# Adaptive-norm transformer layer with two feed-forward blocks and a two-part mixer

A Trainium2 kernel in Tile, and a series of changes to it. Each change is traced through the code, then its result is given.

The kernel runs a modulated feed-forward block, an attention and mLSTM mixer, and a second modulated feed-forward block over 256 tokens of width 2048, keeping the residual in `res`. Weights arrive by DMA, most projection weights through `load_w`, most operands are divided into a high and a low F32R part, and `mm3` adds three TensorE products into PSUM. A Python generator, the ada queue, computes the shift, scale and gate vectors, except the first shift and scale, in small steps; `pump` takes some steps between matmul units, and `need(n)` runs the queue until n parts are done. Each `out_proj` multiplies its PSUM result by the single tile `gate` and adds it to `res`, and `boundary` applies the layer norm and writes the next `xT`. Tile derives semaphores and slot waits from the traced order of reads and writes, while `manual_schedule` fixes the Vector order inside `boundary` and `to_out`.

## The inputs

The reference program's inputs, by name, type and shape:

~~~text
x: float32 [1, 256, 2048]
c: float32 [1, 2048]
w_ada: float32 [1, 2048, 18432]
b_ada: float32 [1, 18432]
ffn1_w_in: float32 [1, 2048, 11264]
ffn1_w_out: float32 [1, 5632, 2048]
ln1_g: float32 [1, 2048]
ln1_b: float32 [1, 2048]
w_in: float32 [1, 2048, 6160]
fox_f_bias: float32 [1, 8]
mlstm_conv_w: float32 [1, 4, 1024]
mlstm_conv_b: float32 [1, 1024]
mlstm_i_bias: float32 [1, 4]
mlstm_f_bias: float32 [1, 4]
mlstm_norm_g: float32 [1, 1024]
w_out: float32 [1, 2048, 2048]
ln2_g: float32 [1, 2048]
ln2_b: float32 [1, 2048]
ffn2_w_in: float32 [1, 2048, 11264]
ffn2_w_out: float32 [1, 5632, 2048]
ln3_g: float32 [1, 2048]
ln3_b: float32 [1, 2048]
~~~

## The kernel

This version passes the check below. Parts that the changes do not touch are left out, as marked.

~~~python
from contextlib import ExitStack
import concourse.bass as bass
import concourse.tile as tile
from concourse import mybir
from concourse._compat import with_exitstack
F32 = mybir.dt.float32
F32R = mybir.dt.float32r
AF = mybir.ActivationFunctionType
ALU = mybir.AluOpType
AX = mybir.AxisListType
PSUM = bass.MemoryType.PSUM
P = 128
T = 256
D = 2048
KD = D // P
DFF = 5632
KF = DFF // P
ALPHA = 2.0 ** 0.25
EPS = 1e-5
NFH = 8
NMH = 4
MV = 256
C_FQ, C_FK, C_FV = 0, 1024, 2048
C_MQ, C_MK, C_MV, C_MO = 3080, 3592, 4104, 5136
QK_SCALE = 128.0 ** -0.5
NEG = -1.0e30
class Rows:
    def __init__(self, sizes, tile_of):
        self.parts = []
        for i, n in enumerate(sizes):
            first = sum(sizes[:i])
            self.parts.append((first, first + n, tile_of(i, n)))
    def __getitem__(self, key):
        p, k, t = key
        a, b = (k.start, k.stop) if isinstance(k, slice) else (k, k + 1)
        first, tile_ = next((f, x) for f, e, x in self.parts if f <= a and b <= e)
        return tile_[p, slice(a - first, b - first) if isinstance(k, slice) else k - first, t]
# ... lines 38 to 45 left out
):
    nc = tc.nc
    V, S, G_, PE, SP = nc.vector, nc.scalar, nc.gpsimd, nc.tensor, nc.sync
    cst = ctx.enter_context(tc.tile_pool(name="cst", bufs=1))
    wp = ctx.enter_context(tc.tile_pool(name="wp", bufs=1))
    def gap(pool, nbytes, name):
        pool.tile([P, nbytes // 4], F32, tag=name, name=name)
    wp.tile([P, 4, 520], F32, tag="raw", bufs=3, name="raw_place")
    gap(wp, 320, "gap_hi")
    wp.tile([P, 1024], F32R, tag="hi", bufs=6, name="hi_place")
    wp.tile([P, 10], F32, tag="sums", bufs=4, name="sums_place")
    wp.tile([P, 2, 3], F32, tag="nm", bufs=4, name="nm_place")
    wp.tile([P, 1024], F32R, tag="lo", bufs=6, name="lo_place")
    ap = ctx.enter_context(tc.tile_pool(name="ap", bufs=1))
    sm = ctx.enter_context(tc.tile_pool(name="sm", bufs=2))
    pm = ctx.enter_context(tc.tile_pool(name="pm", bufs=5, space=PSUM))
    pa = ctx.enter_context(tc.tile_pool(name="pa", bufs=3, space=PSUM))
    def mm_tile(name):
        return pm.tile([P, 512], F32, tag="mm", name=name)
    def aux_tile(name):
        return pa.tile([P, 512], F32, tag="aux", name=name)
    ident = cst.tile([P, P], F32, name="ident")
# ... lines 68 to 70 left out
    tri = ap.tile([P, 2 * P], F32, tag="ahi", name="tri")
# ... lines 72 to 74 left out
    trir = cst.tile([P, 2 * P], F32R, name="trir")
# ... lines 76 to 78 left out
    crow = ap.tile([KD, P], F32, tag="alo", name="crow")
    SP.dma_start(crow, c[0].rearrange("(k p) -> k p", p=P))
    res = cst.tile([P, 2, D], F32, name="res")
    for a in range(2):
        SP.dma_start(res[:, a, :], x[0, a * P:(a + 1) * P, :])
    csil = cst.tile([P, KD], F32, name="csil")
    cps = aux_tile("cps")
    PE.transpose(cps[:, :KD], crow, ident[:KD, :KD])
    S.activation(csil, cps[:, :KD], AF.Silu)
    bcol = cst.tile([P, 9, KD], F32, name="bcol")
    mhalf = cst.tile([P, 8], F32, name="mhalf")
    G_.memset(mhalf, -0.5)
    def load_bcol():
        brow = ap.tile([72, 2, P], F32, tag="ahi", name="brow")
        SP.dma_start(brow, b_ada[0].rearrange("(h r p) -> r h p", h=2, p=P))
        bps = aux_tile("bps")
        for i in range(2):
            PE.transpose(bps[:, i * 72:(i + 1) * 72], brow[:, i, :], ident[:72, :72])
        V.tensor_copy(bcol.rearrange("p v k -> p (v k)"), bps[:, :144])
        for v in (1, 4, 7):
            V.tensor_scalar_add(bcol[:, v, :], bcol[:, v, :], 1.0)
    gbias = cst.tile([P, 16], F32, name="gbias")
    hcol = cst.tile([P, 8, 6], F32, name="hcol")
    def load_mixer_smalls():
        hrow = ap.tile([6, 1024], F32, tag="acc", name="hrow")
# ... lines 104 to 114 left out
    def split(src, hi, lo):
        S.copy(hi, src)
        V.tensor_tensor(out=lo, in0=src, in1=hi.bitcast(F32), op=ALU.subtract)
    scsh = cst.tile([P, 9, KD], F32, name="scsh")
    gate = cst.tile([P, D], F32, name="gate")
    def pair_cols(v, j):
        return w_ada[0, :, v * D:(v + 2) * D].rearrange("k (v n) -> k v n", v=2)[:, :, j * 512:(j + 1) * 512]
    def ada_acc(acc, raw, k):
        if k == 0:
            V.tensor_scalar_mul(acc, raw, csil[:, k:k + 1])
        else:
            V.scalar_tensor_tensor(out=acc, in0=raw, scalar=csil[:, k:k + 1], in1=acc,
                                   op0=ALU.mult, op1=ALU.add)
    def ada_split(acc, tag):
        ahi = ap.tile([P, 512], F32R, tag="ahi", name=f"ahi{tag}")
        alo = ap.tile([P, 512], F32R, tag="alo", name=f"alo{tag}")
        split(acc, ahi, alo)
        return ahi, alo
    def ada_sum(parts, tag):
        bc = aux_tile(f"bc{tag}")
        for i in range(2):
            PE.matmul(bc, onesr, parts[i], start=i == 0, stop=i == 1)
        return bc
    def ada_pair(v, js):
        for j in js:
            src = pair_cols(v, j)
            acc = ap.tile([P, 2, 512], F32, tag="acc", name=f"acc{v}_{j}")
            for k in range(KD):
                raw = ap.tile([P, 2, 512], F32, tag="araw", bufs=2, name=f"ar{v}_{j}_{k}")
                SP.dma_start(raw, src[k * P:(k + 1) * P])
                ada_acc(acc, raw, k)
                yield
            for i in range(2):
                parts = ada_split(acc[:, i, :], f"{v}_{j}_{i}")
                for _ in range(2):
                    yield PAUSE
                bc = ada_sum(parts, f"{v}_{j}_{i}")
                dg = ap.tile([P, 4, P], F32, tag="alo", name=f"dg{v}_{j}_{i}")
# ... lines 153 to 157 left out
    def ada_gate(v, s):
        for j in range(2):
            c0 = v * D + j * 1024
            acc = ap.tile([P, 1024], F32, tag="acc", name=f"acc{v}_{j}")
            for k in range(KD):
                raw = ap.tile([P, 1024], F32, tag="araw", bufs=2, name=f"ar{v}_{j}_{k}")
                SP.dma_start(raw, w_ada[0, k * P:(k + 1) * P, c0:c0 + 1024])
                ada_acc(acc, raw, k)
                yield
            G_.dma_start(gate[:, j * 1024:(j + 1) * 1024], b_ada[0:1, c0:c0 + 1024].to_broadcast([P, 1024]))
            for i in range(2):
                parts = ada_split(acc[:, i * 512:(i + 1) * 512], f"{v}_{j}_{i}")
                for _ in range(2):
                    yield PAUSE
                bc = ada_sum(parts, f"{v}_{j}_{i}")
                gs = gate[:, j * 1024 + i * 512:j * 1024 + (i + 1) * 512]
# ... lines 174 to 177 left out
    PAUSE = 1
    def ada_queue(*parts):
        def gen():
            for p in parts:
                yield from p
                parts_done[0] += 1
                yield PAUSE
        ada_left["g"] = gen()
    parts_done = [0]
    owed = [0]
    def pump(n):
        owed[0] += n
        while owed[0] >= 1:
            if next(ada_left["g"], 0) is PAUSE:
                break
            owed[0] -= 1
    def need(n):
        while parts_done[0] < n and next(ada_left["g"], 0) != 0:
            owed[0] = 0
    def inv_root(dst, vv):
        G_.tensor_tensor(out=dst, in0=vv, in1=mhalf[:, :vv.shape[-1]], op=ALU.pow)
    def together(*gens):
        gens = list(gens)
        while gens:
            gens = [g for g in gens if next(g, 0) is None]
    def row_std(mv, rs, st, tag):
        V.bn_aggr(mv, st)
        yield
        V.tensor_scalar_add(mv[:, 1:2], mv[:, 1:2], EPS)
        yield
        inv_root(rs, mv[:, 1:2])
        yield
    def small(n, tag, name):
        return (wp if tag == "sums" else sm).tile([P, n], F32, tag=tag, bufs=4, name=name)
    def stat_tile(tag):
        return sm.tile([P, 4, 6], F32, tag="st", bufs=6, name=f"st_{tag}")
    seq = [0]
    def ntag():
        seq[0] += 1
        return str(seq[0])
    def modulate_both(v, j, rs, xT):
        xf = npool.tile([P, 4, T], F32, tag="xf", name=f"xf{ntag()}")
        n = xf.rearrange("p k t -> p (k t)").rearrange("p (a n) -> p a n", a=2)
        for a in range(2):
            S.activation(n[:, a, :], res[:, a, j * 512:(j + 1) * 512], AF.Identity, bias=rs[a][:, 1:2],
                         scale=rs[a][:, 0:1])
        yield
        tps = [aux_tile(f"tp{ntag()}") for _ in range(2)]
        for q in range(4):
            for a in range(2):
                PE.transpose(tps[q // 2][:, (2 * (q % 2) + a) * P:(2 * (q % 2) + a + 1) * P],
                             n[:, a, q * P:(q + 1) * P], ident)
        yield
        for q in range(4):
            k = 4 * j + q
            S.activation(xf[:, q, :], tps[q // 2][:, (q % 2) * T:(q % 2 + 1) * T], AF.Identity,
                         bias=scsh[:, v, k:k + 1], scale=scsh[:, v + 1, k:k + 1])
            hi, lo = (x[:, k, :] for x in xT)
            S.copy(hi, xf[:, q, :])
            yield
            V.tensor_tensor(out=lo, in0=xf[:, q, :], in1=hi.bitcast(F32), op=ALU.subtract)
            yield
    def modulate_tile(v, a, k0, nk, rs, xT, xs=None, on_v=False):
        ts_ = slice(a * P, (a + 1) * P)
        n = npool.tile([P, nk * P], F32, tag="n", bufs=2, name=f"n_{ntag()}")
        r = res[:, a, k0 * P:(k0 + nk) * P]
        if on_v:
            V.tensor_scalar(out=n, in0=r, scalar1=rs[:, 0:1], scalar2=rs[:, 1:2], op0=ALU.mult, op1=ALU.add)
        else:
            S.activation(n, r, AF.Identity, bias=rs[:, 1:2], scale=rs[:, 0:1])
        tp = aux_tile(f"tp{ntag()}")
# ... lines 249 to 252 left out
        xf = npool.tile([P, nk, P], F32, tag="xf" if xs is None else "xe", bufs=2 if xs is None else 6,
                        name=f"xf{ntag()}")
        for q in range(nk):
            k = k0 + q
            if q % 2:
                V.tensor_scalar(out=xf[:, q, :], in0=tpv[:, q, :], scalar1=scsh[:, v + 1, k:k + 1],
                                scalar2=scsh[:, v, k:k + 1], op0=ALU.mult, op1=ALU.add)
            else:
                S.activation(xf[:, q, :], tpv[:, q, :], AF.Identity,
                             bias=scsh[:, v, k:k + 1], scale=scsh[:, v + 1, k:k + 1])
# ... lines 263 to 268 left out
    def new_xT(tag):
        return (xp.tile([P, KD, T], F32R, name=f"xhi_{tag}"), xp.tile([P, KD, T], F32R, name=f"xlo_{tag}"))
    def load_w(src, nk, w, name, place=None):
        raw = wp.tile([P, nk, w], F32, tag="raw", bufs=3, name=f"raw_{name}")
        SP.dma_start(raw, src.rearrange("(k p) n -> p k n", p=P))
        h = nk // 2 if nk * w <= 2048 else nk // 4
        for q in range(nk // h):
# ... lines 276 to 281 left out
            hi = wp.tile([P, h, w], F32R, tag="hi", bufs=6, name=f"hi_{name}{q}")
            lo = wp.tile([P, h, w], F32R, tag="lo", bufs=6, name=f"lo_{name}{q}")
# ... lines 284 to 286 left out
    def mm3(o, ah, al, bh, bl, start, stop):
        PE.matmul(o, ah, bh, start=start, stop=False)
        PE.matmul(o, ah, bl, start=False, stop=False)
        return PE.matmul(o, al, bh, start=False, stop=stop)
    def cols_form_a(src, c0, outs, xT, name, npump, halves=(0, 1)):
        xhi, xlo = xT
        for kh in halves:
            for k8, hi, lo in load_w(src[kh * 1024:(kh + 1) * 1024, c0:c0 + 256], 8, 256, f"{name}_{kh}"):
                k = kh * 8 + k8
                for f in range(2):
                    fs = slice(f * P, (f + 1) * P)
                    mm3(outs[f], hi[:, fs], lo[:, fs], xhi[:, k, :], xlo[:, k, :],
                        k == 8 * halves[0], k == 8 * halves[-1] + 7)
            npump()
    def ffn_in(w, xT, hT, j0, tag, npump):
        for j in range(j0, DFF // 256):
            ps = [mm_tile(f"gu_{tag}{j}_{f}") for f in range(2)]
            for gu in range(2):
                cols_form_a(w, gu * DFF + j * 256, [p[:, gu * T:(gu + 1) * T] for p in ps], xT,
                            f"{tag}i{j}_{gu}", npump)
            for f in range(2):
                sg = sm.tile([P, T], F32, tag="sg", bufs=2, name=f"sg_{tag}{j}_{f}")
                S.activation(sg, ps[f][:, :T], AF.Silu)
                V.tensor_tensor(out=hT[:, 2 * j + f, :], in0=sg, in1=ps[f][:, T:], op=ALU.mult)
    def out_proj(w, rows, nk, tag, npump, finish, before=None, turn=0, nheld=3, spare=None):
        st = [stat_tile(f"{tag}{a}") for a in range(2)]
        col = 0
        late = []
        def catch_up(n):
            while n and late:
                if next(late[0], 0) == 0:
                    late.pop(0)
                else:
                    n -= 1
        for width in (1024, 512, 512):
            nb, kn = width // 512, 2048 // width
            nu = nk // kn
            ps = {(a, b): mm_tile(f"o_{tag}{col}{a}{b}") for b in range(nb) for a in range(2)}
            lastg = col + width == D
            held, kept, last = [], [], []
            def products(a, args, w=512, k0=turn, k1=(turn - 1) % nk):
                ts_ = slice(a * P, (a + 1) * P)
                for c in range(0, 512, w):
                    for k, hh, hl, hi, lo in args:
                        for b in range(nb):
                            bs = slice(b * 512 + c, b * 512 + c + w)
                            mm = mm3(ps[a, b][:, c:c + w], hh[:, ts_], hl[:, ts_], hi[:, bs], lo[:, bs],
                                     k == k0, k == k1 and c + w == 512)
                return mm
            def last_products(a, w=512):
                if a == 0:
                    last.append(products(a, held, w))
                    return
                args = held[:-kn] + kept + held[-kn:]
                with tc.issue_after(last[0].ins):
                    products(a, args, w, args[0][0] if kept and nu == nheld + 1 else None, args[-1][0])
            def add_up(a, ps=ps, col=col, bs=range(nb), w=512):
                for b in bs:
                    c0 = col + b * 512
                    for c in range(0, 512, w):
                        cs = slice(c0 + c, c0 + c + w)
                        r, p = res[:, a, cs], ps[a, b][:, c:c + w]
                        V.tensor_tensor(out=p, in0=p, in1=gate[:, cs], op=ALU.mult)
                        yield
                        V.scalar_tensor_tensor(out=r, in0=r, scalar=ALPHA, in1=p, op0=ALU.mult, op1=ALU.add)
                        yield
                    V.bn_stats(st[a][:, c0 // 512, :], res[:, a, c0:c0 + 512])
                    yield
            for i in range(nu):
                u = (i + turn // kn) % nu
                hs = []
                if before:
                    before(u * kn)
                keep = spare and lastg and i == nu - nheld - 1
                place, rows_ = spare() if keep else (None, rows)
                for k in range(u * kn, u * kn + kn, 2):
                    hs += rows_(k)
                for kk, hi, lo in load_w(w[u * kn * P:(u + 1) * kn * P, col:col + width], kn, width,
                                         f"{tag}o{col}_{u}", place):
                    arg = (u * kn + kk, *hs[kk], hi, lo)
                    if keep:
                        products(0, [arg])
                        kept.append(arg)
                    elif lastg and i >= nu - nheld or not lastg and i == nu - 1:
                        held.append(arg)
                    else:
                        for a in range(2):
                            products(a, [arg])
                if not lastg and i == nu - 1:
                    late += [add_up(a, bs=(b,)) for b in range(nb) for a in range(2)]
                    products(0, held)
                    catch_up(2)
                    products(1, held)
                else:
                    catch_up(2)
                if not lastg or i < nu - 4:
                    npump()
            if lastg:
                catch_up(99)
                finish(last_products, add_up, st)
            else:
                col += width
    def ln_params(g, b, tag):
        lg = lnp.tile([P, D], F32, tag="lg", name=f"lg_{tag}")
        lb = lnp.tile([P, D], F32, tag="lb", name=f"lb_{tag}")
        SP.dma_start(lg, g.to_broadcast([P, D]))
        SP.dma_start(lb, b.to_broadcast([P, D]))
        return lg, lb
# ... lines 395 to 428 left out
    def boundary(products, add_up, st, lgb, v, tag, xT, entry, nk):
        mv, rs, sums, mr = ([small(n, t, f"{t}_{tag}{a}") for a in range(2)]
                            for n, t in ((2, "mv"), (1, "rs"), (10, "sums"), (2, "mr")))
        xs = {}
        sq = ap.tile([P, 1024], F32, tag="araw", bufs=2, name=f"sq_{tag}")
        with tc.manual_schedule(engines={mybir.EngineType.DVE}):
            products(0, 256)
            products(1)
            for _ in add_up(0, w=256):
                pass
            together(row_std(mv[0], rs[0], st[0], f"{tag}a0"))
            aff = [ln_affine(a, rs[a], mv[a], lgb, sums[a], sq) for a in range(2)]
            lns = [ln_stats(mr[a], sums[a], f"{tag}m{a}") for a in range(2)]
            for _ in aff[0]:
                pass
            together(lns[0])
            together(lns[0])
            m = [[modulate_tile(v, a, k, 2, mr[a], xT, xs if k < 6 else None, a + k == 0) for k in range(0, 8, 2)]
                 + [modulate_tile(v, a, k, 2, mr[a], xT) for k in range(8, nk, 2)] for a in range(2)]
            m0, m1 = m
            next(m0[0])
            next(m0[1])
            for _ in add_up(1):
                pass
            together(row_std(mv[1], rs[1], st[1], f"{tag}a1"))
            next(m0[0])
# ... lines 455 to 471 left out
            next(m1[2])
            for i in range(3, len(m0)):
                next(m0[i])
                next(m1[i])
# ... lines 476 to 480 left out
                for b in (m0[i], m1[i]):
                    next(entry, None)
                    last = next(b)
        return last, mr, xs
    def to_out(products, add_up, st, lgb):
        mv, rs = ([small(n, t, f"{t}_last{a}") for a in range(2)] for n, t in ((2, "mv"), (1, "rs")))
        with tc.manual_schedule(engines={mybir.EngineType.DVE}):
            products(0, 256)
            products(1, 256)
            def first(a, j):
                r = res[:, a, j * 1024:(j + 1) * 1024]
                V.scalar_tensor_tensor(out=r, in0=r, scalar=mv[a][:, 0:1], in1=lgb[0][:, j * 1024:(j + 1) * 1024],
                                       op0=ALU.subtract, op1=ALU.mult)
            def second(a, c0, c1):
                r = res[:, a, c0:c1]
                V.scalar_tensor_tensor(out=r, in0=r, scalar=rs[a], in1=lgb[1][:, c0:c1], op0=ALU.mult, op1=ALU.add)
                SP.dma_start(out[0, a * P:(a + 1) * P, c0:c1], r)
            for a in range(2):
                for _ in add_up(a, w=256):
                    pass
                together(row_std(mv[a], rs[a], st[a], f"last{a}"))
                for j in range(2):
                    first(a, j)
                if a:
                    second(0, 1536, 2048)
                    second(1, 0, 256)
                    second(1, 256, 512)
                for j in range(a, 3 + a):
                    second(a, j * 512, (j + 1) * 512)
    def cols_1024(raws, xs, split_, load, ps, xT, npump, u0, u1):
        for a in range(2):
            for u, raw in enumerate(raws):
                for q in range(2):
                    k = 2 * u + q
                    for b in range(2):
                        PE.matmul(ps[a, b], xs[a, k], raw(q, b), start=k == 2 * u0, stop=False)
        for u in range(u0 + len(raws), u1):
            for k, hi, lo in split_.get(u) or load(u):
                for a in range(2):
                    ts_ = slice(a * P, (a + 1) * P)
                    for b in range(2):
                        bs = slice(b * 512, (b + 1) * 512)
                        mm3(ps[a, b], xT[0][:, k, ts_], xT[1][:, k, ts_], hi[:, bs], lo[:, bs],
                            k == 2 * u0, k == 2 * u1 - 1)
            npump()
    def entry_of(load, got, u0, u1):
        for u in range(u0, u1):
            got[u] = []
            for item in load(u):
                got[u].append(item)
                yield
    R_F, R_IN, R_OUT, R_MX, R_A, R_B = 1.25, 1.2, 1, 1.42, .9, .6
    NP = 2
    right = dict(side="right")
    def at(rate):
        return lambda: pump(rate)
    hp = tc.alloc_tile_pool(name="hp1", bufs=1)
    hT = Rows([8, 8, 4, KF - 20], lambda i, n: hp.tile([P, n, T], F32, tag=f"hT{i}", name=f"hT1_{i}"))
    h0 = [hp.tile([P, 2, T], F32R, name=f"h0_{i}") for i in range(2)]
    xp = tc.alloc_tile_pool(name="xp1", bufs=1, **right)
    npool = tc.alloc_tile_pool(name="np1", bufs=1, **right)
    xT = new_xT("f1")
    W1 = ffn1_w_in[0]
    def first_ada(j, ws=iter(())):
        src = pair_cols(0, j)
        if j % 2:
            acc = ap.tile([P, 2, 512], F32, tag="acc", name=f"acc0_{j}")
        else:
            acc = gate[:, :1024].rearrange("p (v n) -> p v n", v=2)
        for kk in range(8):
            if kk % 3 == 2:
                raws = []
                for h in range(2):
                    k = 2 * kk + h
                    raw = ap.tile([P, 2, 512], F32, tag="araw", bufs=2, name=f"ar0_{j}_{k}")
                    SP.dma_start(raw, src[k * P:(k + 1) * P])
                    raws.append(raw)
            else:
                raw = wp.tile([P, 2, 2, 512], F32, tag="raw", bufs=3, name=f"ar0_{j}_{kk}")
                for h in range(2):
                    k = 2 * kk + h
                    SP.dma_start(raw[:, h], src[k * P:(k + 1) * P])
                raws = [raw[:, h] for h in range(2)]
            for h in range(2):
                k = 2 * kk + h
                if k < KD - 1:
                    ada_acc(acc, raws[h], k)
                else:
                    for b in range(2):
                        bs = slice(b * 256, (b + 1) * 256)
                        ada_acc(acc[:, :, bs], raws[h][:, :, bs], k)
            if kk == 5:
                mb = modulate_both(0, j, rs0, xT)
            if kk in (5, 6):
                next(mb)
            yield
        cps = aux_tile(f"cp{j}"), mm_tile(f"cq{j}")
        def column(q):
            cp = cps[q % 2][:, q:q + 2]
            for v in range(2):
                PE.matmul(cp[:, v:v + 1], acc[:, v, q * P:(q + 1) * P], ones[:, 0:1], start=True, stop=True)
            k = 4 * j + q
            V.tensor_tensor(out=scsh[:, 0:2, k:k + 1], in0=cp.unsqueeze(2), in1=bcol[:, 0:2, k:k + 1], op=ALU.add)
# ... lines 584 to 597 left out
    NS = 12
    def first_part(f0, f1):
        if f0 < KF:
            return hT[:, f0:f1, :]
        return gate[:, 1024 + (f0 - KF) * T:1024 + (f1 - KF) * T].rearrange("p (f t) -> p f t", t=T)
    def first_w(j, i):
        c0 = (i % 2) * DFF + i // 2 * 512
        for k, hi, lo in load_w(W1[j * 512:(j + 1) * 512, c0:c0 + 512], 4, 512, f"s{j}_{i}"):
            yield 4 * j + k, hi, lo
    def first_in(j, i, ws):
# ... lines 608 to 616 left out
        for b, ps in enumerate(pss):
            f0 = 2 * NS * gu + 4 * q + 2 * b
            part = first_part(f0, f0 + 2).rearrange("p f t -> p (f t)")
            if j == 0:
                S.copy(part, ps)
            else:
                V.tensor_tensor(out=part, in0=part, in1=ps, op=ALU.add)
            if j == 3 and gu:
                for f in range(f0, f0 + 2):
                    sg = sm.tile([P, T], F32, tag="sg", bufs=2, name=f"sgs{f}")
# ... lines 627 to 629 left out
    def ws_halves():
        it = first_w(0, 0)
        for _ in range(2):
            ws.extend(next(it) for _ in range(2))
            yield
# ... lines 635 to 653 left out
    for j in range(4):
        fa = first_ada(j + 1) if j < 3 else load_mixer_smalls()
        for i in range(NS):
            first_in(j, i, ws if i + j == 0 else first_w(j, i))
            for _ in range(i not in (4, 9, 11)):
                next(fa, 0)
            if j == 3 and i > 2:
                pump(R_F)
    npool.release()
    ffn_in(W1, xT, hT, NS, "f1", at(R_IN))
    xp.release()
    lnp = tc.alloc_tile_pool(name="ln1", bufs=1, **right)
    lgb = ln_params(ln1_g, ln1_b, "1")
    for t in ("hhi", "hlo"):
        lnp.tile([P, 2, T], F32R, tag=t, bufs=6, name=f"{t}_place")
    gap(lnp, 320, "gap_h")
    need(1)
    W = w_in[0]
    def mo_raw(u):
        raw = wp.tile([P, 2, 1024], F32, tag="raw", bufs=3, name=f"raw_mo{u}")
        SP.dma_start(raw, W[u * 256:(u + 1) * 256, C_MO:C_MO + 1024].rearrange("(k p) n -> p k n", p=P))
        return lambda q, b: raw[:, q, b * 512:(b + 1) * 512]
    def mo_load(u):
        for k, hi, lo in load_w(W[u * 256:(u + 1) * 256, C_MO:C_MO + 1024], 2, 1024, f"mo_{u}"):
            yield 2 * u + k, hi, lo
    ent = {}
    def finish1(products, add_up, st):
        need(2)
        hp.release()
        ent["xp"] = tc.alloc_tile_pool(name="xp2", bufs=1)
        gap(ent["xp"], 544, "gap_x")
        ent["np"] = tc.alloc_tile_pool(name="np2", bufs=1)
        ent["f"] = (products, add_up, st)
    def h_rows(k):
        if first:
            hhi, hlo = first.pop()
        else:
            hhi = lnp.tile([P, 2, T], F32R, tag="hhi", bufs=6, name=f"hh{ntag()}")
            hlo = lnp.tile([P, 2, T], F32R, tag="hlo", bufs=6, name=f"hl{ntag()}")
        split(hT[:, k:k + 2, :], hhi, hlo)
        return [(hhi[:, q, :], hlo[:, q, :]) for q in range(2)]
    first = [h0]
    def spare1():
        ws = [hp.tile([P, 4, 512], F32R, tag=f"hT{i}", name=f"kept{i}") for i in range(2)]
        hs = hp.tile([P, 4, T], F32R, tag="hT2", name="kept2")
        free = [h0, (hs[:, 0:2, :], hs[:, 2:4, :])]
        def rows_(k):
            hi, lo = free.pop(0)
            split(hT[:, k:k + 2, :], hi, lo)
            return [(hi[:, q, :], lo[:, q, :]) for q in range(2)]
        return lambda k: (ws[0][:, k, :], ws[1][:, k, :]), rows_
    out_proj(ffn1_w_out[0], h_rows, KF, "f1", at(R_OUT), finish1, spare=spare1)
    xp, npool = ent["xp"], ent["np"]
    xT = new_xT("mx")
    raws = [mo_raw(u) for u in range(3)]
    mow = {}
    fence, _, xs = boundary(*ent["f"], lgb, 3, "1", xT, entry_of(mo_load, mow, 3, 6), KD)
    lnp.release()
    mps = {(a, b): mm_tile(f"mo{a}{b}") for a in range(2) for b in range(2)}
    with tc.issue_after(fence.ins):
        cols_1024(raws, xs, mow, mo_load, mps, xT, at(R_MX), 0, 8)
    npool.release()
    xhi, xlo = xT
    mx = tc.alloc_tile_pool(name="mx", bufs=1, **right)
    yF = mx.tile([P, NFH, T], F32, tag="yF", name="yF")
    def m_tile(name, dt=F32):
        return mx.tile([P, 2, MV + 2], dt, tag="m", bufs=9, name=name)
    yM = [m_tile(f"yM{h}") for h in range(NMH)]
    og = [m_tile(f"og{h}") for h in range(NMH)]
    mask2 = mx.tile([P, 2 * P], F32, name="mask2")
# ... lines 724 to 728 left out
    def advance(n):
        for g in list(side):
            if n == 0:
                break
            got = next(g, 0)
            if got == 0:
                side.remove(g)
            n -= got is not True
    def until(names):
        while not done.issuperset(names):
            advance(NP)
    def step():
        pump(R_MX)
        advance(NP)
    def wait(names):
        while not done.issuperset(names):
            yield True
    def cols_form_b(c0, col, ws, use, name):
# ... lines 747 to 762 left out
    def log_sigmoid(dst, src):
        ab = sm.tile([P, 2, 12], F32, tag="ab", bufs=1, name="ab")
        V.scalar_tensor_tensor(out=ab, in0=src, scalar=-1.0, in1=src, op0=ALU.mult, op1=ALU.max)
        S.activation(ab, ab, AF.Exp, scale=-1.0)
        S.activation(ab, ab, AF.Ln, bias=1.0)
        V.tensor_scalar_min(dst, src, 0.0)
        V.tensor_tensor(out=dst, in0=dst, in1=ab, op=ALU.subtract)
    def cumsum_col(dst, lf, n, tag):
        ps = aux_tile(f"cc_{tag}")
        PE.matmul(ps[:, 0:n], triu1[:, :P], lf[:, 0, :], start=True, stop=True)
        PE.matmul(ps[:, n:2 * n], ones, lf[:, 0, :], start=True, stop=False)
        PE.matmul(ps[:, n:2 * n], triu1[:, :P], lf[:, 1, :], start=False, stop=True)
        V.tensor_copy(dst, ps[:, :2 * n].rearrange("p (a n) -> p a n", a=2))
    def form_a_pair(ca, cb, name):
        ps = [mm_tile(f"pr_{name}{i}") for i in range(2)]
        cols_form_a(W, ca, [p[:, :T] for p in ps], xT, f"{name}a", step)
        cols_form_a(W, cb, [p[:, T:] for p in ps], xT, f"{name}b", step)
        return ps
    gz = mx.tile([P, 2, 16], F32, name="gz")
    def use_fv(col, a, ps, w):
        wv = min(w, 1024 - col)
        S.copy(yF[:, col // P:(col + wv) // P, a * P:(a + 1) * P], ps[:, :wv].rearrange("p (h n) -> p h n", n=P))
        if wv < w:
            V.tensor_tensor(out=gz[:, a, 0:8], in0=ps[:, wv:w], in1=gbias[:, 0:8], op=ALU.add)
    lg = mx.tile([P, 2, 12], F32, name="lg")
    ccol = mx.tile([P, 2, 12], F32, name="ccol")
    fcol, mcol = ccol[:, :, 0:8], ccol[:, :, 8:12]
    nfrow = [mx.tile([8, T], F32R, name=f"nfrow{i}") for i in range(2)]
    rowsel = mx.tile([8, 8], F32R, name="rowsel")
    V.tensor_copy(rowsel, ident[:8, :8])
    def fox_head(qs, h):
        yield from wait(["gates"])
        lps = aux_tile(f"lps{h}")
        s = mx.tile([P, 3 * P], F32, tag="s", bufs=2, name=f"s{h}")
        nm = wp.tile([P, 2, 3], F32, tag="nm", bufs=4, name=f"nm{h}")
# ... lines 798 to 818 left out
        if h in (2, 3):
            pT = mx.tile([P, 2, T + 4], F32, tag="u", bufs=2, name=f"pT{h}").rearrange("p a t -> p (a t)")
        else:
            pT = mx.tile([P, 3 * P], F32, tag="pT", bufs=2, name=f"pT{h}")
# ... lines 823 to 834 left out
    def use_mv(col, a, ps, w):
        wv = min(w, 1024 - col)
        for i in range(0, wv, MV):
            S.copy(yM[(col + i) // MV][:, a, :MV], ps[:, i:i + MV])
        if wv < w:
            V.tensor_tensor(out=gz[:, a, 12:16], in0=ps[:, wv:wv + 4], in1=gbias[:, 8:12], op=ALU.add)
            V.tensor_tensor(out=gz[:, a, 8:12], in0=ps[:, wv + 4:w], in1=gbias[:, 12:16], op=ALU.add)
    acol = mx.tile([P, 2, 4], F32, name="acol")
    nacol = mx.tile([P, 2, 4], F32, name="nacol")
    em = mx.tile([P, 2, 4], F32, name="em")
    ng = [mx.tile([4, T], F32R, name=f"ng{i}") for i in range(2)]
    gp = [mx.tile([4, P + T], F32, name=f"gp{i}") for i in range(2)]
# ... lines 847 to 894 left out
    ss = mx.tile([P, 2, NMH], F32, name="ss")
    def hm(h):
        return yM[h][:, :, :MV]
    def mlstm_head(o, h):
# ... lines 899 to 902 left out
        dm = mx.tile([P, T + P], F32, tag="dm", bufs=2, name=f"dm{h}")
# ... lines 904 to 920 left out
        for tt in range(2):
            dn = sm.tile([P, 2], F32, tag="dn", bufs=4, name=f"dn{h}{tt}")
# ... lines 923 to 930 left out
    rr = mx.tile([P, 8], F32, name="rr")
    def mlstm_rms():
        yield from wait([f"head{h}" for h in range(NMH)])
        V.tensor_scalar(out=ss, in0=ss, scalar1=1.0 / MV, scalar2=EPS, op0=ALU.mult, op1=ALU.add)
        inv_root(rr, ss.rearrange("p a n -> p (a n)"))
        done.add("rms")
        yield
# ... lines 938 to 962 left out
    cols_form_b(C_MV, 512, [256, 264], use_mv, "mv")
    side.append(gates())
    cols_form_b(C_MV, 0, [512], use_mv, "mv")
    def new_qk(name, before):
        until(before)
        return mx.tile([P, 2, T], F32, tag="qk", bufs=4, name=name)
    for j in range(2):
# ... lines 970 to 973 left out
        for i in range(2):
            u = mx.tile([P, 2, T + 4], F32, tag="u", bufs=2, name=f"u_{j}_{i}")
            V.memset(u[:, :, 0:4], 0.0)
            S.copy(u[:, :, 4:], ps[i].rearrange("p (a t) -> p a t", a=2))
            us.append(u)
            os_.append(new_qk(f"o_{2 * j + i}", ()))
        side.append(conv_heads(us, os_, 2 * j))
        side += [mlstm_head(o, 2 * j + i) for i, o in enumerate(os_)]
    side.append(mlstm_rms())
    side += [mlstm_out(h) for h in range(NMH)]
    for j in (2, 3, 0, 1):
        ps = form_a_pair(C_FQ + j * 256, C_FK + j * 256, f"f{j}")
        for i in range(2):
            h = 2 * j + i
            qs = new_qk(f"qs{h}", [f"o{h - 4}" if h >= 4 else f"qs{h + 4}"])
            S.mul(qs[:, 0, :], ps[i][:, :T], QK_SCALE)
            S.copy(qs[:, 1, :], ps[i][:, T:])
            side.append(fox_head(qs, h))
    cols_form_b(C_FV, 0, [512], use_fv, "fv")
    done.add("fv0")
    xp.release()
    lnp = tc.alloc_tile_pool(name="ln2", bufs=1)
    lgb = ln_params(ln2_g, ln2_b, "2")
    def before(k):
        until([f"row{i}" for i in (k, k + 1)])
        if k == 2:
            need(4)
    gap(lnp, 224, "gap_y")
    yhi, ylo = (lnp.tile([P, NFH, T], F32R, name=f"y{i}") for i in ("hi", "lo"))
    def y_rows(k):
        if k >= 8:
            return [m_parts[(k - 8) // 2, b] for b in range(2)]
        hi, lo = yhi[:, k:k + 2, :], ylo[:, k:k + 2, :]
        if f"parts{k}" not in done:
            split(yF[:, k:k + 2, :], hi, lo)
            done.add(f"parts{k}")
        return [(hi[:, q, :], lo[:, q, :]) for q in range(2)]
    W2 = ffn2_w_in[0]
    def gu_raw(u):
        raw = wp.tile([P, 2, 2, 512], F32, tag="raw", bufs=3, name=f"raw_gu{u}")
        src = W2[u * 256:(u + 1) * 256, :].rearrange("k (g n) -> k g n", g=2)[:, :, :512]
        for k in range(2):
            SP.dma_start(raw[:, k], src[k * P:(k + 1) * P])
        return lambda q, b: raw[:, q, b, :]
    def gu_load(u):
        raw = gu_raw(u)
        for k in range(2):
            hi = wp.tile([P, 1024], F32R, tag="hi", bufs=6, name=f"hi_gu{u}{k}")
            lo = wp.tile([P, 1024], F32R, tag="lo", bufs=6, name=f"lo_gu{u}{k}")
            for b in range(2):
                split(raw(k, b), hi[:, b * 512:(b + 1) * 512], lo[:, b * 512:(b + 1) * 512])
            yield 2 * u + k, hi, lo
    def finish2(products, add_up, st):
        mx.release()
        ent["xp"] = tc.alloc_tile_pool(name="xp3", bufs=1, **right)
        ent["np"] = tc.alloc_tile_pool(name="np3", bufs=1, **right)
        ent["f"] = (products, add_up, st)
    def spare2():
        los = [mx.tile([P, 512], F32R, tag="qk", bufs=4, name=f"lo_kept{k}") for k in range(4)]
        his = mx.tile([P, 4, 512], F32R, tag="yF", name="hi_kept")
        return lambda k: (his[:, k, :], los[k]), y_rows
    out_proj(w_out[0], y_rows, KD, "mx", step, finish2, before, 4, 3, spare2)
    xp, npool = ent["xp"], ent["np"]
    xT = new_xT("f2")
    raws = [gu_raw(u) for u in range(3)]
    guw = {}
    fence, mr2, xs = boundary(*ent["f"], lgb, 6, "2", xT, entry_of(gu_load, guw, 3, 4), 8)
    lnp.release()
    gups = {(a, g): mm_tile(f"ge{g}{a}") for a in range(2) for g in range(2)}
    with tc.issue_after(fence.ins):
        cols_1024(raws, xs, guw, gu_load, gups, xT, at(R_A), 0, 4)
    npool.release()
    hp = tc.alloc_tile_pool(name="hp2", bufs=1)
    hT = hp.tile([P, KF, T], F32, name="hT2")
    first.append([hp.tile([P, 2, T], F32R, name=f"h1_{i}") for i in range(2)])
    npool = tc.alloc_tile_pool(name="np4", bufs=1, **right)
    def part(a, g):
        i = 36 + 4 * a + 2 * g
        return hT[:, i:i + 2, :].rearrange("p f t -> p (f t)")
    for a in range(2):
        for g in range(2):
            S.copy(part(a, g), gups[a, g])
    def half_in(j, kh, tag):
        ps = [mm_tile(f"{tag}{j}_{f}") for f in range(2)]
        for gu in range(2):
            cols_form_a(W2, gu * DFF + j * 256, [p[:, gu * T:(gu + 1) * T] for p in ps], xT,
                        f"{tag}{j}_{gu}", at(R_B if kh else R_A), (kh,))
        return ps
    for j in range(2, 10):
        if j == 8:
            for _ in mb:
                pass
        if j in (7, 9):
            need(5 if j == 7 else 6)
            mb = modulate_both(6, 2 if j == 7 else 3, mr2, xT)
            next(mb)
        ps = half_in(j, 0, "fh")
        for f in range(2):
            i = 2 * j + f
            S.copy(hT[:, i, :], ps[f][:, :T])
            S.copy(hT[:, i + 16, :], ps[f][:, T:])
    for _ in mb:
        pass
    gups = {(a, g): mm_tile(f"gf{g}{a}") for a in range(2) for g in range(2)}
    cols_1024([], {}, {}, gu_load, gups, xT, at(R_B), 4, 8)
    for a in range(2):
        for g in range(2):
            V.tensor_tensor(out=part(a, g), in0=part(a, g), in1=gups[a, g], op=ALU.add)
        S.activation(part(a, 0), part(a, 0), AF.Silu)
        V.tensor_tensor(out=part(a, 0), in0=part(a, 0), in1=part(a, 1), op=ALU.mult)
    for j in range(2, 10):
# ... lines 1085 to 1091 left out
        for f in range(2):
# ... lines 1093 to 1096 left out
            sg = sm.tile([P, T], F32, tag="sg", bufs=2, name=f"sgf{i}")
            S.activation(sg, g, AF.Silu)
            V.tensor_tensor(out=g, in0=sg, in1=u, op=ALU.mult)
    npool.release()
    ffn_in(W2, xT, hT, 10, "f2", at(R_B))
    need(7)
    xp.release()
    lnp = tc.alloc_tile_pool(name="ln3", bufs=1, **right)
    lgb = ln_params(ln3_g, ln3_b, "3")
    for t in ("hhi", "hlo"):
        lnp.tile([P, 2, T], F32R, tag=t, bufs=6, name=f"{t}_place")
    gap(lnp, 320, "gap_h")
    def finish3(products, add_up, st):
        to_out(products, add_up, st, lgb)
    out_proj(ffn2_w_out[0], h_rows, KF, "f2", at(R_B), finish3)
    hp.release()
    lnp.release()
_INS = ['x', 'c', 'w_ada', 'b_ada', 'ffn1_w_in', 'ffn1_w_out', 'ln1_g', 'ln1_b', 'w_in', 'fox_f_bias',
        'mlstm_conv_w', 'mlstm_conv_b', 'mlstm_i_bias', 'mlstm_f_bias', 'mlstm_norm_g', 'w_out',
        'ln2_g', 'ln2_b', 'ffn2_w_in', 'ffn2_w_out', 'ln3_g', 'ln3_b']
_OUTS = [((1, 256, 2048), 'float32')]
def kernel(**inputs):
# ... lines 1119 to 1125 left out
    for name in _INS:
        a = _np.ascontiguousarray(inputs[name])
        arrays[f"in_{name}_dram"] = a
        args.append(nc.dram_tensor(f"in_{name}_dram", a.shape, _mybir.dt.from_np(a.dtype), kind="ExternalInput").ap())
    for i, (shape, dtype) in enumerate(_OUTS):
        dt = _mybir.dt.from_np(_np.dtype(dtype))
        args.append(nc.dram_tensor(f"out_{i}_dram", shape, dt, kind="ExternalOutput").ap())
# ... lines 1133 to 1137 left out
~~~

## The check

Each version is built for the chip and then run in the instruction-level simulator with its race detector on. The run must end, and the outputs must be finite and agree with the reference within bounds. A version can fail by a data race (a PSUM bank conflict among them), a semaphore race, a deadlock, NaN or inf, wrong values, a read of memory that it has not written, or a refusal by the build. The simulator fills memory that was never written with NaN and refuses most reads of bytes that still belong to an earlier tile. Tile gives a tile its slot at its first write; tiles of one tag take their slots in the order in which the code first writes them, while other ready work may be reordered; a deadlock over slots is found when the kernel is built.

## Change 1, to the kernel above

This one passes the check and is taken as given; some later changes start from it.

~~~diff
--- before.py
+++ after.py
@@ -142,8 +142,8 @@
             for k in range(KD):
                 raw = ap.tile([P, 2, 512], F32, tag="araw", bufs=2, name=f"ar{v}_{j}_{k}")
                 SP.dma_start(raw, src[k * P:(k + 1) * P])
-                ada_acc(acc, raw, k)
-                yield
+                landing.append((acc, raw, k))
+                yield PAUSE if k == KD - 1 else None
             for i in range(2):
                 parts = ada_split(acc[:, i, :], f"{v}_{j}_{i}")
                 for _ in range(2):
@@ -162,8 +162,8 @@
             for k in range(KD):
                 raw = ap.tile([P, 1024], F32, tag="araw", bufs=2, name=f"ar{v}_{j}_{k}")
                 SP.dma_start(raw, w_ada[0, k * P:(k + 1) * P, c0:c0 + 1024])
-                ada_acc(acc, raw, k)
-                yield
+                landing.append((acc, raw, k))
+                yield PAUSE if k == KD - 1 else None
             G_.dma_start(gate[:, j * 1024:(j + 1) * 1024], b_ada[0:1, c0:c0 + 1024].to_broadcast([P, 1024]))
             for i in range(2):
                 parts = ada_split(acc[:, i * 512:(i + 1) * 512], f"{v}_{j}_{i}")
@@ -185,7 +185,12 @@
         ada_left["g"] = gen()
     parts_done = [0]
     owed = [0]
+    landing = []
+    def add_landed():
+        while landing:
+            ada_acc(*landing.pop(0))
     def pump(n):
+        add_landed()
         owed[0] += n
         while owed[0] >= 1:
             if next(ada_left["g"], 0) is PAUSE:
@@ -193,6 +198,7 @@
             owed[0] -= 1
     def need(n):
         while parts_done[0] < n and next(ada_left["g"], 0) != 0:
+            add_landed()
             owed[0] = 0
     def inv_root(dst, vv):
         G_.tensor_tensor(out=dst, in0=vv, in1=mhalf[:, :vv.shape[-1]], op=ALU.pow)
@@ -377,12 +383,15 @@
                     products(0, held)
                     catch_up(2)
                     products(1, held)
-                else:
+                elif nu > 4:
                     catch_up(2)
+                elif not lastg:
+                    catch_up(3)
                 if not lastg or i < nu - 4:
                     npump()
             if lastg:
                 catch_up(99)
+                add_landed()
                 finish(last_products, add_up, st)
             else:
                 col += width
@@ -507,7 +516,7 @@
                     second(1, 256, 512)
                 for j in range(a, 3 + a):
                     second(a, j * 512, (j + 1) * 512)
-    def cols_1024(raws, xs, split_, load, ps, xT, npump, u0, u1):
+    def cols_1024(raws, xs, split_, load, ps, xT, npump, u0, u1, before=None):
         for a in range(2):
             for u, raw in enumerate(raws):
                 for q in range(2):
@@ -515,6 +524,8 @@
                     for b in range(2):
                         PE.matmul(ps[a, b], xs[a, k], raw(q, b), start=k == 2 * u0, stop=False)
         for u in range(u0 + len(raws), u1):
+            if before:
+                before(u)
             for k, hi, lo in split_.get(u) or load(u):
                 for a in range(2):
                     ts_ = slice(a * P, (a + 1) * P)
@@ -1063,19 +1074,26 @@
         if j == 8:
             for _ in mb:
                 pass
-        if j in (7, 9):
-            need(5 if j == 7 else 6)
-            mb = modulate_both(6, 2 if j == 7 else 3, mr2, xT)
+        if j == 7:
+            need(5)
+            mb = modulate_both(6, 2, mr2, xT)
             next(mb)
         ps = half_in(j, 0, "fh")
         for f in range(2):
             i = 2 * j + f
             S.copy(hT[:, i, :], ps[f][:, :T])
             S.copy(hT[:, i + 16, :], ps[f][:, T:])
-    for _ in mb:
-        pass
+    def last_features(u):
+        if u == 5:
+            need(6)
+            mb.append(modulate_both(6, 3, mr2, xT))
+            next(mb[0])
+        if u == 6:
+            for _ in mb[0]:
+                pass
+    mb = []
     gups = {(a, g): mm_tile(f"gf{g}{a}") for a in range(2) for g in range(2)}
-    cols_1024([], {}, {}, gu_load, gups, xT, at(R_B), 4, 8)
+    cols_1024([], {}, {}, gu_load, gups, xT, at(R_B), 4, 8, last_features)
     for a in range(2):
         for g in range(2):
             V.tensor_tensor(out=part(a, g), in0=part(a, g), in1=gups[a, g], op=ALU.add)
~~~

## Change 2, on top of change 1

This one passes the check and is taken as given; a later change starts from it.

~~~diff
--- before.py
+++ after.py
@@ -192,7 +192,7 @@
     def pump(n):
         add_landed()
         owed[0] += n
-        while owed[0] >= 1:
+        while owed[0] >= 1 and len(landing) < 2:
             if next(ada_left["g"], 0) is PAUSE:
                 break
             owed[0] -= 1
~~~

## Change 3, on top of change 2

~~~diff
--- before.py
+++ after.py
@@ -524,8 +524,6 @@
                     for b in range(2):
                         PE.matmul(ps[a, b], xs[a, k], raw(q, b), start=k == 2 * u0, stop=False)
         for u in range(u0 + len(raws), u1):
-            if before:
-                before(u)
             for k, hi, lo in split_.get(u) or load(u):
                 for a in range(2):
                     ts_ = slice(a * P, (a + 1) * P)
~~~

The change removes the call of `before(u)` from the unit loop of `cols_1024`, while the parameter and the argument `last_features` remain. Two things are to be checked: whether columns 12 to 15 of both `xT` tiles are written before units 6 and 7 read them, and whether the sixth part of the ada queue is finished before anything depends on it.

`xT = new_xT("f2")` makes two tiles of `KD` = 16 columns in pool "xp3". `boundary` gets `nk` = 8, so its `modulate_tile` calls cover columns 0 to 7. The `modulate_both(6, 2, mr2, xT)` started at `j == 7` and exhausted at `j == 8` writes `k = 4 * j + q`, columns 8 to 11. Columns 12 to 15 are written only by `modulate_both(6, 3, mr2, xT)`, which stands only inside `last_features`. That function reaches `cols_1024` as `before`, and the deleted `before(u)` was its only call. The call with bounds 4 and 8 still reads `xT[0][:, k, ts_]` for k = 8 to 15: units 4 and 5 find their columns, and unit 6 asks for column 12 of a tile that has no writer there.

By the place of `need(6)`, the sixth part feeds `scsh` for that same `modulate_both`, which directly follows it. Since it never runs, nothing here reads the part unfinished.

Pool "xp3" is taken on the right side after `mx.release()`, so these bytes still belong to mixer tiles. The matmul of unit 6 reads them as `xhi`; a chip would multiply leftover data.

Verdict: it reads memory that it has not written, or goes out of bounds.

Result: the version read memory that it had not written, or went out of bounds.

~~~text
RuntimeError: Attempt to read data for sbuf tensor xhi_f2_12296 (id: 1630) accessed memory that's potentially conflicting with
  - u_1_0_10099 (line 984, id: 1336)
  - pT2_11916 (line 829, id: 1560)
~~~

## Change 4, on top of change 1

~~~diff
--- before.py
+++ after.py
@@ -142,8 +142,8 @@
             for k in range(KD):
                 raw = ap.tile([P, 2, 512], F32, tag="araw", bufs=2, name=f"ar{v}_{j}_{k}")
                 SP.dma_start(raw, src[k * P:(k + 1) * P])
-                landing.append((acc, raw, k))
-                yield PAUSE if k == KD - 1 else None
+                ada_acc(acc, raw, k)
+                yield
             for i in range(2):
                 parts = ada_split(acc[:, i, :], f"{v}_{j}_{i}")
                 for _ in range(2):
@@ -162,8 +162,8 @@
             for k in range(KD):
                 raw = ap.tile([P, 1024], F32, tag="araw", bufs=2, name=f"ar{v}_{j}_{k}")
                 SP.dma_start(raw, w_ada[0, k * P:(k + 1) * P, c0:c0 + 1024])
-                landing.append((acc, raw, k))
-                yield PAUSE if k == KD - 1 else None
+                ada_acc(acc, raw, k)
+                yield
             G_.dma_start(gate[:, j * 1024:(j + 1) * 1024], b_ada[0:1, c0:c0 + 1024].to_broadcast([P, 1024]))
             for i in range(2):
                 parts = ada_split(acc[:, i * 512:(i + 1) * 512], f"{v}_{j}_{i}")
@@ -185,12 +185,7 @@
         ada_left["g"] = gen()
     parts_done = [0]
     owed = [0]
-    landing = []
-    def add_landed():
-        while landing:
-            ada_acc(*landing.pop(0))
     def pump(n):
-        add_landed()
         owed[0] += n
         while owed[0] >= 1:
             if next(ada_left["g"], 0) is PAUSE:
@@ -198,7 +193,6 @@
             owed[0] -= 1
     def need(n):
         while parts_done[0] < n and next(ada_left["g"], 0) != 0:
-            add_landed()
             owed[0] = 0
     def inv_root(dst, vv):
         G_.tensor_tensor(out=dst, in0=vv, in1=mhalf[:, :vv.shape[-1]], op=ALU.pow)
@@ -383,15 +377,12 @@
                     products(0, held)
                     catch_up(2)
                     products(1, held)
-                elif nu > 4:
+                else:
                     catch_up(2)
-                elif not lastg:
-                    catch_up(3)
                 if not lastg or i < nu - 4:
                     npump()
             if lastg:
                 catch_up(99)
-                add_landed()
                 finish(last_products, add_up, st)
             else:
                 col += width
~~~

The change removes `landing` and `add_landed`, puts `ada_acc` directly after each load again, and restores `catch_up(2)`, while `last_features` stays in `cols_1024`. Two things are to be checked: whether each `acc` holds all `KD` terms when `ada_split` reads it, and whether `need(6)` and the last `modulate_both` complete columns 12 to 15 of `xT` before units 6 and 7 use them.

In `ada_pair` and `ada_gate` each pass of `for k in range(KD)` traces the load, then `ada_acc(acc, raw, k)`, then `yield`. `ada_split` follows the loop in the same generator. Wherever `pump` or `need` stops, the split is therefore traced after all sixteen accumulations, k = 0 writing `acc` and k = 1 to 15 adding, and Tile orders the reads of `acc` after them. No load is left without its accumulation when `boundary` fixes the Vector order, so `sq` waits for no `araw` reader traced later.

`cols_1024` calls `before(u)` ahead of each unit's loads and products. At u = 5, `need(6)` runs the queue until six parts are done, and the first step of `modulate_both(6, 3, mr2, xT)` is traced. At u = 6 the loop over `mb[0]` exhausts it, writing `hi` and `lo` for k = 12 to 15 before units 6 and 7 read them. Units 4 and 5 read columns 8 to 11, finished at `j == 8`. The two `tps` come from `pa` (three banks), while `gups` holds four of the five in `pm`.

Verdict: it passes the check.

Result: the version passed the check.

## Change 5, to the kernel above

~~~diff
--- before.py
+++ after.py
@@ -678,7 +678,7 @@
             yield 2 * u + k, hi, lo
     ent = {}
     def finish1(products, add_up, st):
-        need(2)
+        need(6)
         hp.release()
         ent["xp"] = tc.alloc_tile_pool(name="xp2", bufs=1)
         gap(ent["xp"], 544, "gap_x")
@@ -994,10 +994,12 @@
     xp.release()
     lnp = tc.alloc_tile_pool(name="ln2", bufs=1)
     lgb = ln_params(ln2_g, ln2_b, "2")
+    units = []
     def before(k):
         until([f"row{i}" for i in (k, k + 1)])
-        if k == 2:
-            need(4)
+        units.append(k)
+        if len(units) in (8, 12):
+            need(9 if len(units) == 8 else 10)
     gap(lnp, 224, "gap_y")
     yhi, ylo = (lnp.tile([P, NFH, T], F32R, name=f"y{i}") for i in ("hi", "lo"))
     def y_rows(k):
~~~

The change raises `need(2)` to `need(6)` in `finish1` and replaces `need(4)` in `before` with `need(9)` and `need(10)` at the eighth and twelfth units. Two things are to be checked: whether `gate` still holds the first projection's values when `boundary` runs the remaining `add_up`, and whether `gate` holds the mixer's values for every `add_up` of the `w_out` projection.

`gate` is one tile, overwritten in place by each `ada_gate` through `G_.dma_start(gate[:, j * 1024:(j + 1) * 1024]`. In the version it starts from, `need(2)` precedes `boundary`, and `need(4)` is the only printed demand on the queue between `boundary` and the mixer's first `add_up`, so the mixer's gate lies in the third or fourth part. By the end of `catch_up(99)`, columns 0 to 1535 of the first projection have been added; columns 1536 to 2047 are left to `add_up(0, w=256)` and `add_up(1)` in `boundary`. Now `need(6)` in `finish1` traces six parts ahead of both. Tile keeps that order, so these 512 columns are multiplied by the mixer's gate.

The eighth call of `before` is unit i = 7 of the 1024-wide group, ahead of the first mixer `add_up`. `need(9)` there goes beyond seven, the count that `need(7)` demands for the last projection, so that projection's gate replaces the mixer's before any mixer `add_up`. This is a second fault. The first is met earlier, since it already corrupts `res` before the first layer norm, and the output values are wrong.

Verdict: it gives wrong values.

Result: the version gave wrong values.

~~~text
output 0 (1, 256, 2048): relative error 3.441e-01 (under 2e-2 is asked for); farthest at (0, 46, 1816): -0.4212721884250641 for -2.6846024990081787
~~~
